# Two-layer model: sparse attention, state-space and pooling branches, gated feed-forward

A Trainium2 kernel in Tile, and a series of changes to it. Each change is traced through the code, then its result is given.

Most weights pass through one stream of slots of up to 1024 columns: the Sync queue fetches `raw`, Scalar rounds it to `whi`, Vector subtracts to get `wlo`, and TensorE multiplies both by activations kept as hi and lo halves. A full unit accumulates in a 512-column PSUM bank of its own, and its evacuation generator folds the two halves and frees the bank. Index scoring, attention, state-space, pooling and split work runs as generators stepped between slots under a credit budget, and `require` or `wait_for` on keys in `done` orders their code. Branch gates go to the eight-buffer `th` ring or to tiles that reuse another tag, `evac_proj` uses them up into `m`, and `split_task` turns `m` into `mh` for the output projection. Tile orders the engines and hands a tag's slot to the next tile once every access to the earlier one is finished.

## The inputs

The reference program's inputs, by name, type and shape:

~~~text
x: float32 [1, 256, 2048]
c: float32 [1, 2048]
positions: int32 [1, 256]
w_ada: float32 [2, 2048, 12288]
b_ada: float32 [2, 12288]
g_norm1: float32 [2, 2048]
g_norm2: float32 [2, 2048]
w_in: float32 [2, 2048, 2888]
g_q: float32 [2, 128]
g_k: float32 [2, 128]
a_re: float32 [2, 32, 64]
a_im: float32 [2, 32, 64]
b_re: float32 [2, 32, 64, 16]
b_im: float32 [2, 32, 64, 16]
c_re: float32 [2, 32, 16, 64]
c_im: float32 [2, 32, 16, 64]
d_skip: float32 [2, 512]
log_dt: float32 [2, 32]
w_glu: float32 [2, 512, 512]
w_pool: float32 [2, 4, 128, 128]
pool_scale: float32 [2, 512]
p_a: float32 [2, 1024, 2048]
p_b: float32 [2, 512, 2048]
p_c: float32 [2, 512, 2048]
w_gate: float32 [2, 3, 2048, 2048]
b_gate: float32 [2, 3, 2048]
w_out: float32 [2, 2048, 2048]
w_up: float32 [2, 2048, 11008]
conv_w: float32 [2, 3, 5504]
conv_b: float32 [2, 5504]
w_down: float32 [2, 5504, 2048]
~~~

## The kernel

This version passes the check below. Parts that the changes do not touch are left out, as marked.

~~~python
import math
from contextlib import ExitStack
from types import SimpleNamespace
import numpy as np
import concourse.bass as bass
import concourse.tile as tile
from concourse import mybir
F32 = mybir.dt.float32
F32R = mybir.dt.float32r
I32 = mybir.dt.int32
AF = mybir.ActivationFunctionType
OP = mybir.AluOpType
AX = mybir.AxisListType
PSUM = bass.MemoryType.PSUM
DEPTH = 2
D = 2048
T = 256
KT = D // 128
H = 8
HI = 8
DI = 64
WB = 512
DFF = 5504
FT = DFF // 128
FA = 22
TOPK = 64
EPS = 1e-6
NEG = -1e30
MARK = -3e38
OFF = -2e38
SCALE = 128 ** -0.5
WINDOWS = (2, 4, 8, 16)
KVW = 64 + 8 + 128 + 128
SLOT = 1024
NRAW, NHI, NLO, NADA, APRE = 4, 4, 3, 4, 4
FREE = "free"
_P, _Q = {}, {}
# ... lines 38 to 44 left out
PW = sum(w for _, w in _P.values())
QW = sum(w for _, w in _Q.values())
C_ID, C_ONE, C_FREQ, C_POOL, C_SEL = 0, 128, 256, 272, 336
CW = 337
def _parts(value, bits, n):
    out, rest = [], value
    for _ in range(n - 1):
        e = math.floor(math.log2(abs(rest)))
        q = 2.0 ** (e - bits + 1)
        p = math.floor(rest / q) * q
        out.append(p)
        rest -= p
    return out + [float(np.float32(rest))]
FREQ = (500000.0 ** (-np.arange(16) * (2.0 / 32))).astype(np.float32)
PIO2 = _parts(math.pi / 2, 12, 4)
LN2 = _parts(math.log(2.0), 14, 2)
MAGIC = 1.5 * 2.0 ** 23
FIRST = 48
ADA_PLAN = ((0, 18), (8, 34), (18, 50), (30, 66), (48, 66), (140, 128), (204, 160), (296, 192), (460, 296), (580, 320), (670, 356), (770, 384))
ADA = [(0, [(1, t), (0, t)], 2 if t < 4 else 4, True) for t in (0, 2, 4, 8, 12)]
for _l in range(DEPTH):
    if _l:
        ADA += [(_l, [(p, t + j) for j in (0, 4) for p in (1, 0)], 4, False) for t in (0, 8)]
    ADA += [(_l, [(2, t) for t in range(0, 16, 4)], 4, not _l)]
    ADA += [(_l, [(p, t + j) for j in (0, 4) for p in (4, 3)], 4, not _l or t == 0) for t in (0, 8)]
    ADA += [(_l, [(5, t) for t in range(0, 16, 4)], 4, False)]
EARLY = ("oa", "big8", "qiT", "u", "m2k0", "m2k1", "pt0", "pt1")
class Unit:
    def __init__(self, nk, rhs, evac, after=None, full=False):
        self.nk, self.rhs, self.evac, self.full = nk, rhs, evac, full
        self.cnt, self.ps, self.bank = 0, None, None
        self.after, self.before = after, False
        if after:
            after.before = True
class Pools:
    def __init__(self, early, late):
        self.early, self.late = early, late
    def tile(self, shape, dtype, name, tag, bufs=1):
        pool = self.early if tag in EARLY else self.late
        return pool.tile(shape, dtype, name=name, tag=tag, bufs=bufs)
class Kernel:
    def __init__(self, ctx, tc, a):
        self.tc, self.nc, self.a = tc, tc.nc, a
        nc = self.nc
        self.cpool = ctx.enter_context(tc.tile_pool(name="cpool", bufs=1))
        self.spool = ctx.enter_context(tc.tile_pool(name="spool", bufs=1))
        self.hpool = ctx.enter_context(tc.tile_pool(name="hpool", bufs=1))
        self.epool = ctx.enter_context(tc.tile_pool(name="epool", bufs=1))
        self.psum = ctx.enter_context(tc.tile_pool(name="psum", bufs=1, space=PSUM))
        self.slots = []
        self.tasks, self.low, self.evacs, self.fresh = [], [], [], []
        self.done = set()
        self.credit = 0.0
        self.acredit = 0.0
        self.banks = list(range(8))
        self.left = 0
        self.raw, self.hi, self.lo = {}, {}, {}
        self.slot_no = 0
        self.ada_tiles, self.ada_next, self.ada_on_pe = {}, 0, True
        dpool = ctx.enter_context(tc.tile_pool(name="dpool", bufs=1, space=bass.MemoryType.DRAM))
        self.x_save = dpool.tile([128, KT, T], F32, name="x_save")
        ctx.enter_context(tc.manual_schedule())
    @staticmethod
    def size(ap):
        n = 1
        for s in ap.shape[1:]:
            n *= s
        return n
    def tt(self, out, a, b, op):
        self.credit -= 0.069 + 1.04e-3 * self.size(out)
        self.nc.vector.tensor_tensor(out, a, b, op=op)
    def stt(self, out, a, s, b, op0, op1):
        self.credit -= (0.069 if isinstance(s, float) else 0.13) + 1.04e-3 * self.size(out)
        self.nc.vector.scalar_tensor_tensor(out, a, s, b, op0=op0, op1=op1)
    def ts(self, out, a, s1, s2, op0, op1=None):
        self.credit -= 0.069 + 0.7e-3 * self.size(out)
        if op1 is None:
            self.nc.vector.tensor_scalar(out, a, s1, None, op0=op0)
        else:
            self.nc.vector.tensor_scalar(out, a, s1, s2, op0=op0, op1=op1)
    def vcopy(self, out, a):
        self.credit -= 0.069 + 0.7e-3 * self.size(out)
        self.nc.vector.tensor_copy(out, a)
    def act(self, out, a, func, bias=0.0, scale=1.0, accum_out=None):
        self.acredit -= 0.2 + 0.833e-3 * self.size(out)
        if accum_out is None:
            self.nc.scalar.activation(out, a, func, bias=bias, scale=scale)
        else:
            self.nc.scalar.activation(out, a, func, bias=bias, scale=scale, accum_out=accum_out)
    def mm(self, out, lhsT, rhs, start=True, stop=True):
        self.nc.tensor.matmul(out, lhsT, rhs, start=start, stop=stop)
    def spawn(self, gen, provides=(), low=False):
        (self.low if low else self.tasks).append((gen, provides))
    def spawn_evac(self, gen):
        self.fresh.append(gen)
    def step_evacs(self):
        for g in list(self.evacs):
            try:
                next(g)
            except StopIteration:
                self.evacs.remove(g)
        self.evacs += self.fresh
        self.fresh = []
    def step_task(self, t, force=False):
        while force or (self.credit > 0 and self.acredit > -1.0):
            try:
                if next(t[0]) is None:
# ... lines 152 to 155 left out
    def step(self):
        self.step_evacs()
        for t in list(self.low):
            self.step_task(t, force=self.ada_on_pe)
        for t in list(self.tasks):
            self.step_task(t)
    def require(self, *keys):
        for key in keys:
            n = 0
            while key not in self.done:
                self.step_evacs()
                for t in self.tasks + self.low:
                    if key[0] in t[1] or n > 20:
                        self.step_task(t, force=True)
                n += 1
                assert n < 1000, key
    def finish(self):
        self.slot_no += 10000
        while self.tasks or self.low or self.evacs or self.fresh:
            self.step_evacs()
            for t in self.tasks + self.low:
                self.step_task(t, force=True)
        self.slot_no -= 10000
    def wait_for(self, *keys):
        for key in keys:
            while key not in self.done:
                yield None
    def bank(self):
        i = self.banks.pop(0)
        return i, self.psum.tile([128, 512], F32, name=f"b{i}", tag=f"b{i}")
    def take_bank(self, left=None):
        while len(self.banks) <= (self.left if left is None else left):
            yield None
        return self.bank()
    def free_bank(self, i):
        if i is not None:
            self.banks.append(i)
    def mm_bank(self):
        n = 0
        while not self.banks:
            self.step_evacs()
            n += 1
            if n > 20:
                for t in self.tasks:
                    self.step_task(t, force=True)
            assert n < 1000
        return self.bank()
    def freeing(self, gen, banks):
        for v in gen:
            if v == FREE:
                self.banks += banks
                banks = []
            else:
                yield v
        self.banks += banks
    def fold(self, ps, tile):
        if ps.shape[1] == T:
            return ps
        x = tile()
        self.act(x, ps[:, T:], AF.Copy)
        yield None
        self.tt(x, x, ps[:, :T], OP.add)
        yield FREE
        yield None
        return x
    def add_scaled(self, x, ps, scale):
        for i in range(ps.shape[1] // T):
            self.stt(x, ps[:, i * T:(i + 1) * T], scale, x, OP.mult, OP.add)
    def fold_tile(self, tag, bufs):
        return lambda: self.epool.tile([128, T], F32, name="fo", tag=tag, bufs=bufs)
    def stream(self, slots, pre=None):
        n = len(self.slots)
        for src, emit in slots:
            self.slots.append(SimpleNamespace(src=src, w=src.shape[1], emit=emit, pre=pre))
            pre = None
        return n
    def block_slots(self, src, blocks):
        assert src.shape[0] == -(-len(blocks) // 8)
        parts = [blocks[i:i + 8] for i in range(0, len(blocks), 8)]
        return [(src[p, :, :len(bl) * 128], self.block_emitter(bl)) for p, bl in enumerate(parts)]
    def stream_blocks(self, src, blocks, pre=None):
        return self.stream(self.block_slots(src, blocks), pre)
    def block_emitter(self, bl):
        def emit(hi, lo):
            for j, (u, k) in enumerate(bl):
                self.block(u, k, hi[:, j * 128:(j + 1) * 128], lo[:, j * 128:(j + 1) * 128])
        return emit
    def block(self, u, k, hi, lo):
        x = u.rhs(k)
        first, last = u.cnt == 0, u.cnt == u.nk - 1
        u.cnt += 1
        if first:
            if u.after:
                ps = u.after.bank[1]
            else:
                u.bank = self.mm_bank()
                ps = u.bank[1]
            u.ps = ps if u.full else ps[:, T:] if u.after else ps[:, :T]
        ps = u.ps
        if u.full:
            self.nc.tensor.matmul(ps, hi, x, start=first, stop=False, skip_group_check=True)
            self.nc.tensor.matmul(ps[:, T:], lo, x[:, :T], start=False, stop=last, skip_group_check=True)
            if last:
                self.spawn_evac(self.freeing(u.evac(ps), [u.bank[0]]))
            return
        ops = [(hi, x[:, :T]), (lo, x[:, :T]), (hi, x[:, T:])]
        if not first:
            ops.reverse()
        shared = bool(u.after or u.before)
        for i, (w, r) in enumerate(ops):
            self.nc.tensor.matmul(ps, w, r, start=first and i == 0 and not u.after,
                                  stop=last and i == 2 and not u.before, skip_group_check=shared)
        if last:
            self.spawn_evac(self.freeing(u.evac(ps), [] if u.before else [(u.after or u).bank[0]]))
    def fetch(self, s):
        if s < len(self.slots):
            o = self.slots[s]
            self.raw[s] = self.spool.tile([128, SLOT], F32, name="raw", tag="raw", bufs=NRAW)
            self.nc.sync.dma_start(self.raw[s][:, :o.w], o.src)
    def make_hi(self, s):
        if s < len(self.slots):
            o = self.slots[s]
            self.hi[s] = self.spool.tile([128, SLOT], F32R, name="whi", tag="whi", bufs=NHI)
            self.act(self.hi[s][:, :o.w], self.raw[s][:, :o.w], AF.Copy)
    def make_lo(self, s):
        if s < len(self.slots):
            o = self.slots[s]
            self.lo[s] = self.spool.tile([128, SLOT], F32R, name="wlo", tag="wlo", bufs=NLO)
            self.tt(self.lo[s][:, :o.w], self.raw.pop(s)[:, :o.w], self.hi[s][:, :o.w].bitcast(F32), OP.subtract)
            self.fetch(s + NRAW)
    def run_stream(self):
        n = len(self.slots)
        for s in range(n):
# ... lines 289 to 291 left out
            self.make_lo(s + NLO - 1)
            if o.pre:
                o.pre()
            o.emit(self.hi.pop(s), self.lo.pop(s))
            self.credit = max(min(self.credit + 2.6 * o.w / SLOT, 2.0), -2.0)
# ... lines 297 to 299 left out
    def start_stream(self):
        for s in range(NHI - 1):
            self.make_hi(s)
        for s in range(NLO - 1):
            self.make_lo(s)
    def exp(self, pool, out, x, w):
        tmp = pool.tile([128, 6, w], F32, name="ftmp", tag="prod")
# ... lines 307 to 335 left out
    def sincos(self, pool, sin, cos, x, w):
        tmp = pool.tile([128, 7, w], F32, name="ftmp", tag="prod")
# ... lines 338 to 386 left out
    def ada_fetch(self, upto):
        while self.ada_next < upto:
            i = self.ada_next
            pool, bufs = self.ada_ring if i < 64 and i % (NADA + APRE) < APRE else (self.cpool, NADA)
            t = pool.tile([128, 1024], F32, name="adaw", tag="adaw", bufs=bufs)
# ... lines 392 to 394 left out
    def ada_group(self, i0, l, chunks, wt, on_pe, ahead, last):
        def mine(i, n):
            self.ada_fetch(min(i + n, last))
            return [self.ada_tiles.pop(i + j) for j in range(n)]
# ... lines 399 to 415 left out
        else:
            for g in range(m):
                acc = self.cpool.tile([128, 512], F32, name="acc", tag="acc", bufs=1)
# ... lines 419 to 442 left out
        acc = self.cpool.tile([128, 512], F32, name="acc", tag="acc", bufs=1)
# ... lines 444 to 457 left out
    def ada_columns(self, acc, wt):
        b, ps = yield from self.take_bank()
        for j in range(wt):
            self.nc.tensor.transpose(ps[:, j * 128:(j + 1) * 128], acc[:, j * 128:(j + 1) * 128], self.ident)
        yield None
        return b, ps[:, :128 * wt].rearrange("p (j s) -> p j s", j=wt)
    def ada_done(self, l, part, t, x):
        n = x.shape[1]
        ts = slice(16 * part + t, 16 * part + t + n)
        self.tt(self.mod[l][:, ts], x, self.vec(l, "b_ada")[:, ts], OP.add)
        self.done |= {("mod", l, part, t + j) for j in range(n)}
    def ada_task(self, lo, hi, ahead, last):
        i = sum(2 * wt * len(chunks) for _, chunks, wt, _ in ADA[:lo])
        for l, chunks, wt, on_pe in ADA[lo:hi]:
            yield from self.ada_group(i, l, chunks, wt, on_pe, ahead, last)
            i += 2 * wt * len(chunks)
    def ada_early(self, n):
        return n > np.interp(self.slot_no, *zip(*ADA_PLAN))
    def load_lvecs(self, l):
        self.lvecs = self.cpool.tile([128, QW], F32, name="lvecs", tag="lvecs", bufs=1)
        self.nc.scalar.dma_start(self.lvecs, self.a["lvecs"][l])
    def need_mod(self, l, part):
        self.slot_no += 10000
        self.require(*[("mod", l, part, t) for t in range(KT)])
        self.slot_no -= 10000
    def vec(self, l, name):
        if name in _P:
            o, w = _P[name]
            return self.vecs[:, l, o:o + w]
        o, w = _Q[name]
        return self.lvecs[:, o:o + w]
    def sq_acc(self, x, n):
        sq = self.epool.tile([128, T], F32, name="sq", tag="sq", bufs=3)
        self.act(sq, x, AF.Square)
        yield None
        if n == 0:
            self.sqa = self.cpool.tile([128, T], F32, name="sqa", tag="sqa", bufs=1)
# ... lines 495 to 499 left out
    def rstd_row(self):
# ... lines 501 to 505 left out
        v = self.cpool.tile([128, 2], F32, name="rv", tag="rv", bufs=2)
# ... lines 507 to 511 left out
    def rsqrt(self, out, v, w):
        self.nc.gpsimd.tensor_tensor(out, v, self.mhalf.to_broadcast([128, w]), op=OP.pow)
    def norm(self, l, which, x):
        b, ps = self.rstd_row()
        rs = self.epool.tile([128, T], F32, name="rs", tag="rs", bufs=1)
        self.act(rs, ps[:, :T], AF.Copy)
        sh, sc = (0, 1) if which == 1 else (3, 4)
        self.hn = SimpleNamespace(
            l=l, x=x, rs=rs, first=(b, ps[:, :T]), sh=sh, sc=sc, n=0, gain=self.vec(l, "g1" if which == 1 else "g2"),
            g=self.cpool.tile([128, KT], F32, name="gsc", tag="gsc", bufs=2),
            h=self.hpool.tile([128, KT, 2 * T], F32R, name="h", tag="h", bufs=1))
    def hrhs(self, k):
        o = self.hn
        while o.n < min(k + 4, KT):
# ... lines 526 to 534 left out
            ts = [self.epool.tile([128, T], F32, name="nt", tag="nt", bufs=3) for _ in ks]
# ... lines 536 to 546 left out
    def wide_slots(self, src, unit):
        npc, _, per, w = src.shape
        return [(src[p].rearrange("p k w -> p (k w)"), self.wide_emitter(unit, p * per, per, w)) for p in range(npc)]
    def wide_emitter(self, unit, k0, n, w):
        per = 4 if unit.acc else KT
        def emit(hi, lo):
            if k0 % per == 0:
                unit.banks, unit.ps = zip(*[self.mm_bank() for _ in range(2)])
            for i in range(n):
                k = k0 + i
                x = self.hrhs(k)
                wh, wl = hi[:, i * w:(i + 1) * w], lo[:, i * w:(i + 1) * w]
                for t in range(2):
                    ps = unit.ps[t][:, :w]
                    xh = x[:, t * 128:(t + 1) * 128]
                    xl = x[:, T + t * 128:T + (t + 1) * 128]
                    self.mm(ps, xh, wh, start=k % per == 0, stop=False)
                    self.mm(ps, xh, wl, start=False, stop=False)
                    self.mm(ps, xl, wh, start=False, stop=k % per == per - 1)
            if (k0 + n) % per == 0:
                if unit.acc:
                    self.spawn_evac(self.partial(unit, k0 // per, unit.ps, unit.banks, w))
                else:
                    self.spawn_evac(unit.evac(unit.ps, unit.banks))
        return emit
    def partial(self, unit, c, ps, banks, w):
        for t in range(2):
            self.add_up(unit.acc[t][:, :w], ps[t][:, :w], c)
            self.free_bank(banks[t])
        if c == 3:
            yield from unit.evac(unit.acc, (None, None))
    def add_up(self, acc, ps, c):
        if c:
            self.tt(acc, acc, ps, OP.add)
        else:
            self.act(acc, ps, AF.Copy)
    def rope(self, x, nh, half, t):
        c, s = (self.cosq, self.sinq) if half == 16 else (self.cosi, self.sini)
        w = 2 * half
        pa = self.mx.tile([128, nh, w], F32, name="ra", tag="ra", bufs=1)
        pb = self.mx.tile([128, nh, w], F32, name="rb", tag="rb", bufs=1)
        def bc(tab, lo, hi):
            return tab[:, t, lo:hi].unsqueeze(1).to_broadcast([128, nh, hi - lo])
# ... lines 590 to 593 left out
    def evac_qi(self, ps, banks):
        st = self.st
        st.qiT = self.mx.tile([128, 4, T], F32, name="qiT", tag="qiT")
        xs = []
        for t in range(2):
            x = self.mx.tile([128, 8, DI], F32, name="qi", tag=f"m2k{t}")
# ... lines 600 to 614 left out
    def evac_kv(self, ps, banks):
        st = self.st
        mx = self.mx
        st.kT = mx.tile([128, T], F32, name="kT", tag="kT")
        st.kiT = mx.tile([128, T], F32, name="kiT", tag="kiT")
        st.v = mx.tile([128, 2, 128], F32, name="v", tag="v")
        st.wi = mx.tile([128, 2, HI], F32, name="wi", tag="wi")
        k = mx.tile([128, 2, 128], F32, name="k", tag="k")
        ki = mx.tile([128, 2, 2, DI], F32, name="ki", tag="ki")
        ss = mx.tile([128, 2], F32, name="ssk", tag="ssk")
# ... lines 625 to 649 left out
    def evac_q(self, c):
        def gen(ps, banks):
            st = self.st
            yield from self.wait_for(("q", st.l, 0) if c else ("qi", st.l))
            if c == 0:
                st.qT = self.mx.tile([128, H, T], F32, name="qT", tag="big8")
            ss = self.mx.tile([128, 2, 4], F32, name="ssq", tag="ssq", bufs=2)
            xs = []
            for t in range(2):
                x = self.mx.tile([128, 4, 128], F32, name="q", tag=f"m2k{t}")
# ... lines 660 to 682 left out
    def index_task(self, t):
# ... lines 684 to 688 left out
        sc = mx.tile([128, nk], F32, name="isc", tag=f"isc{t}")
        order = [h for r in range(2) for h in range(r, HI, 2)]
        for g in range(HI // per):
# ... lines 692 to 699 left out
            rl = mx.tile([128, 512], F32, name="rl", tag=f"pt{t}")
# ... lines 701 to 712 left out
        wk = [mx.tile([128, nk], F32, name="wk", tag=f"wk{i}{t}") for i in range(2)]
        m8 = mx.tile([128, 8], F32, name="m8", tag=f"m8{t}")
# ... lines 715 to 726 left out
    def attention_task(self, part):
# ... lines 728 to 731 left out
        if st.oa is None:
            st.oa = mx.tile([128, H, 2 * T], F32R, name="oa", tag="oa")
        for t in range(2):
# ... lines 735 to 737 left out
            for g in range(part, H // per, 2):
# ... lines 739 to 745 left out
                lg = mx.tile([128, per, nk], F32, name="lg", tag=f"m2k{part}")
                mxv = mx.tile([128, 3, per], F32, name="mxv", tag=f"mxv{part}")
# ... lines 748 to 762 left out
                pt = mx.tile([128, t + 1, per, 128], F32, name="pt", tag=f"pt{part}")
# ... lines 764 to 785 left out
    def evac_copy(self, name, j, dst, tag, c=None):
        def gen(ps):
            if getattr(self.st, dst, None) is None:
                setattr(self.st, dst, self.mx.tile([128, 4, T], F32, name=dst, tag=tag))
# ... lines 790 to 799 left out
    def move_p(self):
        st = self.st
        yield from self.wait_for(("qk", st.l, 0), ("qk", st.l, 1), *[("pa", st.l, j) for j in range(4)])
        st.p = self.mx.tile([128, 4, T], F32, name="p", tag="qiT")
# ... lines 804 to 807 left out
    def s5_prepare(self, l, mx):
        st = self.p5 = SimpleNamespace()
        def t(name, w=16):
            pool = self.cpool if name in ("r", "sn", "cs", "nsn") else mx
            return pool.tile([128, w], F32, name=name, tag="s_" + name, bufs=1)
        cp = [mx.tile([128, 16, 32], F32, name="cp", tag="cp", bufs=2) for _ in range(2)]
# ... lines 814 to 827 left out
        st.e0 = self.cpool.tile([128, 16, 2, 16], F32, name="e0", tag="e0", bufs=1)
        u1 = mx.tile([128, 16, 8], F32, name="e0a", tag="e0a")
# ... lines 830 to 860 left out
        st.cc = self.cpool.tile([128, 2, 16, 32], F32, name="cc", tag="cc", bufs=1)
        tmp = mx.tile([128, 16, 32], F32, name="ctmp", tag="e0t")
# ... lines 863 to 873 left out
    def s5_tables(self, pair):
        p5 = self.p5
        tbs = [self.mx.tile([128, 2, T], F32, name="tb", tag="tb", bufs=2) for _ in pair]
        prs = self.mx.tile([128, 2, 2, 128], F32, name="pr", tag="prod", bufs=2)
# ... lines 878 to 890 left out
    def s5_task(self):
# ... lines 892 to 894 left out
        for j in range(4):
            bp = mx.tile([128, 2, 128], F32, name="bp", tag="bp", bufs=2)
            self.nc.gpsimd.dma_start(bp, self.a["b_ssm"][l, :, j])
            yb, yp = yield from self.take_bank()
            for i0 in (0, 2):
# ... lines 900 to 910 left out
                for i, tb, (b, bu) in zip((i0, i0 + 1), tbs, bus):
                    p = mx.tile([128, 4, T], F32, name="prod", tag="prod", bufs=2)
                    ps.append(p)
                    self.tt(p[:, 0:2], bu, tb[:, 0:2], OP.mult)
                    self.tt(p[:, 2:4], bu, tb[:, ::-1], OP.mult)
# ... lines 916 to 928 left out
                    yield 1
                for n, (ci, qi) in enumerate(((0, 0), (0, 1), (1, 3), (1, 2))):
                    for i, p in zip((i0, i0 + 1), ps):
                        self.mm(yp[32 * i:32 * i + 32, :T], p5.cc[:, ci, 4 * j + i, :], p[:, qi], start=n == 0,
# ... lines 933 to 935 left out
            g, g2 = (self.epool.tile([128, T], F32, name="yt", tag="sq", bufs=3) for _ in range(2))
# ... lines 937 to 947 left out
        st.yh = mx.tile([128, 4, 2 * T], F32R, name="yh", tag="big8")
        yield from self.split([(st.u[:, j], st.yh[:, j, :T], st.yh[:, j, T:], None) for j in range(4)])
        self.done.add(("y", l))
    def split(self, parts):
        for i in range(len(parts) + 1):
            if i < len(parts):
# ... lines 954 to 961 left out
    def evac_glu(self, n):
        def gen(ps):
            st = self.st
            if n == 0:
                st.ob = self.mx.tile([128, 4, 2 * T], F32R, name="ob", tag="oa")
            t = self.epool.tile([128, T], F32, name="e1", tag=("sq", "nt")[n % 2], bufs=3)
            self.act(t, ps, AF.Tanh, scale=0.25)
            yield None
            self.stt(st.u[:, n], t, 1.0, st.u[:, n], OP.add, OP.mult)
            self.act(st.ob[:, n, :T], st.u[:, n], AF.Copy, scale=0.25)
            yield None
            self.stt(st.ob[:, n, T:], st.u[:, n], 0.25, st.ob[:, n, :T].bitcast(F32), OP.mult, OP.subtract)
            self.done.add(("ob", st.l, n))
        return gen
    def pool_task(self):
        st, mx, l = self.st, self.mx, self.st.l
        wps = []
        for g, win in enumerate(WINDOWS):
            yield from self.wait_for(("p", l, g))
            wps.append(mx.tile([128, 128], F32, name="wp", tag="wp", bufs=4))
# ... lines 982 to 984 left out
            while m < win:
                nx = self.epool.tile([128, T], F32, name="pw", tag="nt", bufs=3)
# ... lines 987 to 997 left out
        st.oc = mx.tile([128, 4, 2 * T], F32R, name="oc", tag="big8")
        pss = []
        for g in range(4):
            if g % 2 == 0:
                b, ps = yield from self.take_bank()
            pss.append((b, ps[:, g % 2 * T:][:, :T]))
            self.mm(pss[g][1], wps[g], st.p[:, g])
        yield None
        sc = self.vec(l, "pool_scale")
        for g, (_, ps) in enumerate(pss):
            self.act(st.oc[:, g, :T], ps, AF.Copy, scale=sc[:, g:g + 1])
        yield None
        for g, (b, ps) in enumerate(pss):
            self.stt(st.oc[:, g, T:], ps, sc[:, g:g + 1], st.oc[:, g, :T].bitcast(F32), OP.mult, OP.subtract)
            if g % 2:
                self.free_bank(b)
        self.done.add(("oc", l))
    def evac_gate(self, br, n):
        def gen(ps):
            st = self.st
            if br == 2:
                t = st.m[:, n]
            elif br == 1 and 8 <= n < 12:
                if n == 8:
                    st.th4 = self.mx.tile([128, 4, T], F32, name="th4", tag="qiT")
                t = st.th[br, n] = st.th4[:, n - 8]
            else:
                t = st.th[br, n] = self.epool.tile([128, T], F32, name="th", tag="th", bufs=8)
            x = yield from self.fold(ps, lambda: t)
            self.act(t, x, AF.Tanh, bias=st.bgh[:, 16 * br + n:16 * br + n + 1], scale=0.5)
            self.done.add(("th", st.l, br, n))
        return gen
    def evac_proj(self, br, n):
        def gen(ps):
            st = self.st
            x = yield from self.fold(ps, self.fold_tile("nt", 3))
            yield from self.wait_for(("th", st.l, br, n))
            if br == 2:
                self.stt(st.m[:, n], st.m[:, n], 1.0, x, OP.add, OP.mult)
            else:
                th = st.th.pop((br, n))
                self.stt(th, th, 1.0, x, OP.add, OP.mult)
                self.tt(st.m[:, n], st.m[:, n], th, OP.add)
            self.done.add(("m", br, st.l, n))
        return gen
    def layer(self, l):
        a = self.a
        st = SimpleNamespace(l=l, th={}, u=None, p=None, oa=None, bias={})
        hrhs = self.hrhs
        def start_mixer():
            if l > 0:
                self.require(*[("x", l - 1, n) for n in range(KT)])
                self.load_lvecs(l)
                self.norm(l, 1, self.x)
            self.left = 0
            self.st = st
        def open_mixer():
# ... lines 1055 to 1060 left out
            self.mx.late = self.mxs.enter_context(self.tc.tile_pool(name=f"mb{l}", bufs=1))
            if l == 0:
                self.spawn(self.move_p(), ("p",))
            st.bgh = self.mx.tile([128, 48], F32, name="bgh", tag="bgh")
            self.ts(st.bgh, self.vec(l, "b_gate"), 0.5, None, OP.mult)
            self.spawn(self.pool_task(), ("oc",))
            for t in range(2):
                self.spawn(self.index_task(t), ("idx", "qk"))
            for part in range(2):
                self.spawn(self.attention_task(part), ("oa", "lg", "oc"))
            self.spawn(self.s5_task(), ("y",))
        u_order = [(j, k) for k in range(KT) for j in range(4)]
        def narrow(c, name, acc):
            units = []
            for j in range(4):
                units.append(Unit(4, hrhs, self.evac_copy(name, j, acc, "u", c), after=units[-1] if j % 2 else None))
            src = a["w_u" if name == "u" else "w_p"][l, 2 * c:2 * c + 2]
            return self.block_slots(src, [(units[j], k) for j, k in u_order[16 * c:16 * c + 16]])
        def start_layer():
            start_mixer()
            part = self.mx.tile([128, 4, 2, 512], F32, name="part", tag="oa")
            for i in range(3):
                wide[i].acc = [part[:, i, t] for t in range(2)]
            wide[3].acc = [self.mx.tile([128, 512], F32, name="part", tag=f"pt{t}") for t in range(2)]
            st.pa = part[:, 3].rearrange("p t (j q) -> p (t j) q", q=T)
        wide = [SimpleNamespace(evac=e, acc=l == 0)
                for e in (self.evac_q(0), self.evac_q(1), self.evac_qi, self.evac_kv)]
        sq0, sq1, si, sk = (self.wide_slots(a[n][l], u) for n, u in zip(("w_q0", "w_q1", "w_qi", "w_kv"), wide))
        if l == 0:
            for c in range(4):
                r = slice(2 * c, 2 * c + 2)
                su = narrow(c, "u", "u")
                n = self.stream([s for i in range(2) for s in (su[i], si[r][i], sk[r][i])]
                                + sq0[r] + sq1[r] + narrow(c, "pa", "pa"), start_layer if c == 0 else None)
            self.slots[n + 1].pre = open_mixer
        else:
            units = []
            for j in range(4):
                units.append(Unit(KT, hrhs, self.evac_copy("u", j, "u", "u"), after=units[-1] if j % 2 else None))
            su = self.block_slots(a["w_u"][l], [(units[j], k) for j, k in u_order])
            for c in range(4):
                r = slice(2 * c, 2 * c + 2)
                self.stream(su[r] + si[r] + sk[r], start_mixer if c == 0 else None)
            self.slots[-5].pre = open_mixer
            self.stream(sq0 + sq1)
        def pool_projection():
            bl = []
            for j in range(4):
                u = Unit(KT, hrhs, self.evac_copy("p", j, "p", "qiT"), full=True)
                bl += [(u, k) for k in range(KT)]
            self.stream_blocks(a["w_p"][l], bl, pre=lambda: self.require(("qk", l, 0), ("qk", l, 1)))
        def src(attr, *keys):
            def rhs(k):
                self.require(*keys)
                return getattr(st, attr)[:, k]
            return rhs
        def gates(br, ns, pre=None):
            bl = []
            for n in ns:
                u = Unit(KT, hrhs, self.evac_gate(br, n), full=True)
                bl += [(u, k) for k in range(KT)]
            i0 = 16 * br + ns[0]
            self.stream_blocks(a["w_gate"][l, 2 * i0:2 * (i0 + len(ns))], bl, pre=pre)
        def proj(br, name, nk, rhs, ns, pre=None):
            bl = []
            for n in ns:
                u = Unit(nk, rhs, self.evac_proj(br, n), full=nk >= 8)
                bl += [(u, k) for k in range(nk)]
            p0 = ns[0] * nk // 8
            self.stream_blocks(a[name][l, p0:p0 + len(ns) * nk // 8], bl, pre=pre)
        def alloc_m():
            st.m = self.hpool.tile([128, KT, T], F32, name="m", tag="xm", bufs=1)
        every = list(range(KT))
        gates(2, every[:8], pre=alloc_m)
        if l > 0:
            pool_projection()
        gates(2, every[8:])
        oa = src("oa", ("oa", l, 0), ("oa", l, 1))
        if l == 0:
            gates(0, every[:8])
        proj(2, "p_c", 4, src("oc", ("oc", l)), every)
        if l == 0:
            proj(0, "p_a", 8, oa, every[:8])
        for g in range(0 if l else 4, 8):
            ns = every[2 * g:2 * g + 2]
            gates(0, ns)
            proj(0, "p_a", 8, oa, ns)
        def yrhs(k):
            self.require(("y", l))
            return st.yh[:, k]
        def obrhs(k):
            self.require(("ob", l, k))
            return st.ob[:, k]
        units = [Unit(4, yrhs, self.evac_glu(n)) for n in range(4)]
        gates(1, every[:10])
        self.stream_blocks(a["w_glu"][l], [(u, k) for u in units for k in range(4)])
        gates(1, every[10:12])
        proj(1, "p_b", 4, obrhs, every[:4])
        gates(1, every[12:])
        proj(1, "p_b", 4, obrhs, every[4:], pre=lambda: self.spawn(self.split_task(st), ("mh", "split")))
        def load_x():
            self.require(("split", l))
            self.x = self.hpool.tile([128, KT, T], F32, name="x", tag="xm", bufs=1)
            srcx = a["xT"] if l == 0 else self.x_save
            for g in range(4):
                self.nc.gpsimd.dma_start(self.x[:, 4 * g:4 * g + 4], srcx[:, 4 * g:4 * g + 4])
            self.need_mod(l, 2)
            gt = self.cpool.tile([128, KT], F32, name="gth", tag="gth", bufs=1)
            self.ts(gt, self.mod[l][:, 32:48], 0.5, None, OP.mult)
            st.gth = gt
        def mrhs(k):
            self.require(("mh", l, k))
            return st.mh[:, k]
        units = [Unit(KT, mrhs, self.evac_out(st, n), full=True) for n in range(KT)]
        order = self.out_order()
        bl = [(units[n], k) for n, k in order]
        n = self.stream_blocks(a["w_out"][l], bl)
        self.slots[n + 1].pre = load_x
        def open_ffn():
            self.require(*[("x1", l, n) for n in range(KT)])
            self.mxs.close()
            self.fx = ExitStack()
            self.fp = self.fx.enter_context(self.tc.tile_pool(name=f"fp{l}", bufs=1))
            self.norm(l, 2, self.x)
            st.hid = {}
        def hidrhs(k):
            self.require(("hid", l, k))
            return st.hid[k]
        ups = []
        for i in range(FT):
            p = SimpleNamespace(i=i)
            ua = Unit(KT, hrhs, self.evac_a(st, p), full=True)
            ub = Unit(KT, hrhs, self.evac_b(st, p), full=True)
            ups.append((ua, ub))
        def up(lo, hi, pre=None):
            bl = [(ups[i][e], k) for i, e, k in self.up_order(lo, hi)]
            return self.stream_blocks(a["w_up"][l, 4 * lo:4 * hi], bl, pre=pre)
        def down(lo, hi, name, final):
            units = [Unit(hi - lo, hidrhs, self.evac_down(st, n, final), full=True) for n in range(KT)]
            self.stream_blocks(a[name][l], [(units[n], k) for n, k in self.down_order(lo, hi)],
                               pre=lambda: self.need_mod(l, 5))
        def prepare():
            if l + 1 < DEPTH:
                self.spawn(self.s5_prepare(l + 1, self.fp), ("p5",))
        up(0, FA + 1, pre=open_ffn)
        n = len(self.slots)
        down(0, FA, "w_down_a", False)
        self.slots[n + 1].pre = prepare
        up(FA + 1, FT)
        down(FA, FT, "w_down_b", True)
    @staticmethod
    def out_order():
        o = [(n, k) for ks in (range(12), range(12, KT)) for n in range(4) for k in ks]
        return o + [(n, k) for n in range(4, KT) for k in range(KT)]
    @staticmethod
    def up_order(lo, hi):
        o = [(i, e, k) for k in range(KT) for i in (lo, lo + 1) for e in range(2)] if lo == 0 else []
        return o + [(i, e, k) for i in range(lo + (2 if o else 0), hi) for k in range(KT) for e in range(2)]
    @staticmethod
    def down_order(lo, hi):
        late = hi - 2
        o = [(n, k) for n in (0, 1) for k in range(lo, late)]
        o += [(n, k) for n in (0, 1) for k in range(late, hi)]
        return o + [(n, k) for n in range(2, KT) for k in range(lo, hi)]
    def split_task(self, st):
        l = st.l
        st.mh = self.hpool.tile([128, KT, 2 * T], F32R, name="mh", tag="h", bufs=1)
        for n in range(0, KT, 4):
            yield from self.wait_for(*[("m", 1, l, n + i) for i in range(4)])
            yield from self.split([(st.m[:, k], st.mh[:, k, :T], st.mh[:, k, T:], ("mh", l, k))
                                   for k in range(n, n + 4)])
        self.done.add(("split", l))
    def evac_out(self, st, n):
        def gen(ps):
            self.add_scaled(self.x[:, n], ps, st.gth[:, n:n + 1])
            yield FREE
            yield from self.sq_acc(self.x[:, n], n)
            self.done.add(("x1", st.l, n))
        return gen
    def evac_a(self, st, p):
        def gen(ps):
            l, i = st.l, p.i
            cw = self.vec(l, "conv_w")
            x = self.fp.tile([128, T], F32, name="fa", tag="fa", bufs=2)
            p.t = self.fp.tile([128, T], F32, name="ft", tag="ft", bufs=3)
            p.th = self.fp.tile([128, T], F32, name="fth", tag="fth", bufs=3)
            yield from self.fold(ps, lambda: x)
            self.act(p.t, x, AF.Identity, scale=cw[:, 3 * i + 2:3 * i + 3], bias=self.vec(l, "conv_b")[:, i:i + 1])
            yield None
            self.stt(p.t[:, 1:], x[:, :T - 1], cw[:, 3 * i + 1:3 * i + 2], p.t[:, 1:], OP.mult, OP.add)
            self.stt(p.t[:, 2:], x[:, :T - 2], cw[:, 3 * i:3 * i + 1], p.t[:, 2:], OP.mult, OP.add)
            self.act(p.th, p.t, AF.Tanh, scale=0.5)
            p.stage = True
        return gen
    def evac_b(self, st, p):
        def gen(ps):
            l, i = st.l, p.i
            x = yield from self.fold(ps, self.fold_tile("th", 8))
            while not getattr(p, "stage", False):
                yield None
            yield None
            hid = self.fp.tile([128, 2 * T], F32R, name="hid", tag="hid", bufs=23)
            self.stt(p.th, p.th, 1.0, p.t, OP.add, OP.mult)
            self.tt(p.t, p.th, x, OP.mult)
            self.act(hid[:, :T], p.t, AF.Copy, scale=0.5)
            yield None
# ... lines 1267 to 1282 left out
    def run(self):
        nc, a = self.nc, self.a
        self.const = self.cpool.tile([128, CW], F32, name="const")
        self.vecs = self.cpool.tile([128, DEPTH, PW], F32, name="vecs")
        cin = self.cpool.tile([128, KT], F32, name="cin")
        posi = self.cpool.tile([128, 2], I32, name="posi")
# ... lines 1289 to 1295 left out
        self.mhalf = self.cpool.tile([128, 1], F32, name="mhalf")
        nc.vector.memset(self.mhalf, -0.5)
        self.mod = [self.cpool.tile([128, 96], F32, name=f"mod{l}") for l in range(DEPTH)]
        self.cact = self.cpool.tile([128, KT], F32, name="cact")
# ... lines 1300 to 1304 left out
        self.x = self.hpool.tile([128, KT, T], F32, name="x", tag="xm", bufs=1)
# ... lines 1306 to 1309 left out
        pre = self.fx.enter_context(self.tc.tile_pool(name="pre", bufs=1))
# ... lines 1311 to 1327 left out
    def open_early(self, l):
        self.mxs = ExitStack()
        self.mx = Pools(self.mxs.enter_context(self.tc.tile_pool(name=f"ma{l}", bufs=1)), None)
# ... lines 1331 to 1339 left out
    def rope_tables(self, pre, posi):
        c = self.cpool
        posf = pre.tile([128, 2], F32, name="posf")
        self.vcopy(posf, posi)
        ang, sn, cs = (pre.tile([128, 2, 16], F32, name=n) for n in ("ang", "sn", "cs"))
# ... lines 1345 to 1349 left out
        self.cosq, self.sinq = (c.tile([128, 2, 32], F32, name=n) for n in ("cosq", "sinq"))
        self.cosi, self.sini = (c.tile([128, 2, 16], F32, name=n) for n in ("cosi", "sini"))
# ... lines 1352 to 1366 left out
def _nmajor(w):
    k, n = w.shape
    return _layout(w, [(i, j) for j in range(n // 128) for i in range(k // 128)])
def _wide(w, per):
    n = w.shape[1]
    npc = -(-KT // per)
    x = w.reshape(KT, 128, n)
    if npc * per != KT:
        x = np.concatenate([x, np.zeros((npc * per - KT, 128, n), w.dtype)])
    return np.ascontiguousarray(x.reshape(npc, per, 128, n).transpose(0, 2, 1, 3))
def _ada(w, chunks, wt, by_k):
    w = w.reshape(KT, 128, 6, 2048)
    x = np.stack([w[:, :, part, 128 * t:128 * (t + wt)] for part, t in chunks])
    x = x.transpose(1, 0, 2, 3) if by_k else x
    return x.reshape(-1, 8 // wt, 128, 128 * wt).transpose(0, 2, 1, 3).reshape(-1, 128, 1024)
def _cols(v):
    return v.reshape(-1, 128).T
# ... lines 1384 to 1426 left out
    def per_layer(fn, x):
        return np.stack([fn(x[l]) for l in range(DEPTH)])
# ... lines 1429 to 1444 left out
def program(arrays):
    import concourse.bacc as bacc
    nc = bacc.Bacc("TRN2", target_bir_lowering=False, num_devices=1)
    a = {n: nc.dram_tensor("in_" + n, v.shape, mybir.dt.from_np(v.dtype), kind="ExternalInput").ap()
         for n, v in arrays.items()}
    a["out"] = nc.dram_tensor("out", (128, KT, T), F32, kind="ExternalOutput").ap()
# ... lines 1451 to 1453 left out
def kernel(**inputs):
    from concourse.bass_utils import run_bass_kernel_spmd
    arrays = _arrays(inputs)
    nc = program(arrays)
    r = run_bass_kernel_spmd(nc, [{"in_" + n: v for n, v in arrays.items()}], core_ids=[0])
    y = r.results[0]["out"]
    return np.ascontiguousarray(y.transpose(1, 0, 2).reshape(D, T).T)[None]
~~~

## The check

Each version is built for the chip and then run in the instruction-level simulator with its race detector on. The run must end, and the outputs must be finite and agree with the reference within bounds. A version can fail by a data race (a PSUM bank conflict among them), a semaphore race, a deadlock, NaN or inf, wrong values, a read of memory that it has not written, or a refusal by the build. The simulator fills memory that was never written with NaN and refuses most reads of bytes that still belong to an earlier tile. Tile gives a tile its slot at its first write; tiles of one tag take their slots in the order in which the code first writes them, while other ready work may be reordered; a deadlock over slots is found when the kernel is built.

## Change 1, to the kernel above

~~~diff
--- before.py
+++ after.py
@@ -1021,6 +1021,10 @@
                 if n == 8:
                     st.th4 = self.mx.tile([128, 4, T], F32, name="th4", tag="qiT")
                 t = st.th[br, n] = st.th4[:, n - 8]
+            elif br == 1 and 12 <= n < 14:
+                if n == 12:
+                    st.th2 = self.mx.tile([128, 2, T], F32, name="th2", tag="m2k0")
+                t = st.th[br, n] = st.th2[:, n - 12]
             else:
                 t = st.th[br, n] = self.epool.tile([128, T], F32, name="th", tag="th", bufs=8)
             x = yield from self.fold(ps, lambda: t)
~~~

The gate tiles of branch 1 for n = 12 and 13 move from the th ring to a new two-part tile, th2, under tag m2k0. Two things are to be checked: whether every access to the earlier m2k0 tiles, lg included, can finish without waiting on work behind th2's first write, and whether evac_proj has read both halves of th2 before mxs.close().

Tag `m2k0` is in `EARLY` and has one buffer. Its earlier tiles are `qi` and `q` for t = 0 and `lg` of attention part 0; once `lg` is written, the other two have given the slot up. `lg` leads to `st.oa`, and every p_a projection goes through `src("oa", ("oa", l, 0), ("oa", l, 1))`. All p_a slots stand in the stream before `gates(1, every[:10])`, while `th2` is first written by `fold`'s Copy for n = 12. `th2` feeds only `st.m`, so each `lg` access finishes without it. At 2 × 256 × 4 = 2048 bytes per partition, `th2` is as large as `q`.

`evac_proj` pops `st.th2[:, 0]` or `st.th2[:, 1]`, uses it in `self.stt` and `self.tt`, and then adds `("m", 1, l, n)`. `split_task` waits for keys 12 to 15 before it splits that group. `mrhs` requires `("mh", l, k)` for all sixteen k, and each `evac_out` adds `("x1", l, n)` after that. `open_ffn` requires every x1 key before `self.mxs.close()`, so both halves are read while the pool is open.

Verdict: it passes the check.

Result: the version passed the check.

## Change 2, on top of change 1

~~~diff
--- before.py
+++ after.py
@@ -238,7 +238,24 @@
     def block_emitter(self, bl):
         def emit(hi, lo):
             for j, (u, k) in enumerate(bl):
-                self.block(u, k, hi[:, j * 128:(j + 1) * 128], lo[:, j * 128:(j + 1) * 128])
+                if not u.full:
+                    self.block(u, k, hi[:, j * 128:(j + 1) * 128], lo[:, j * 128:(j + 1) * 128])
+            later = []
+            for j, (u, k) in enumerate(bl):
+                if u.full:
+                    x = u.rhs(k)
+                    if u.cnt == 0:
+                        u.bank = self.mm_bank()
+                        u.ps = u.bank[1]
+                    self.nc.tensor.matmul(u.ps, hi[:, j * 128:(j + 1) * 128], x, start=u.cnt == 0, stop=False,
+                                          skip_group_check=True)
+                    u.cnt += 1
+                    later.append((u, j, x, u.cnt == u.nk))
+            for u, j, x, last in later:
+                self.nc.tensor.matmul(u.ps[:, T:], lo[:, j * 128:(j + 1) * 128], x[:, :T], start=False, stop=last,
+                                      skip_group_check=True)
+                if last:
+                    self.spawn_evac(self.freeing(u.evac(u.ps), [u.bank[0]]))
         return emit
     def block(self, u, k, hi, lo):
         x = u.rhs(k)
@@ -250,14 +267,8 @@
             else:
                 u.bank = self.mm_bank()
                 ps = u.bank[1]
-            u.ps = ps if u.full else ps[:, T:] if u.after else ps[:, :T]
+            u.ps = ps[:, T:] if u.after else ps[:, :T]
         ps = u.ps
-        if u.full:
-            self.nc.tensor.matmul(ps, hi, x, start=first, stop=False, skip_group_check=True)
-            self.nc.tensor.matmul(ps[:, T:], lo, x[:, :T], start=False, stop=last, skip_group_check=True)
-            if last:
-                self.spawn_evac(self.freeing(u.evac(ps), [u.bank[0]]))
-            return
         ops = [(hi, x[:, :T]), (lo, x[:, :T]), (hi, x[:, T:])]
         if not first:
             ops.reverse()
@@ -1156,12 +1167,14 @@
             self.require(("ob", l, k))
             return st.ob[:, k]
         units = [Unit(4, yrhs, self.evac_glu(n)) for n in range(4)]
-        gates(1, every[:10])
+        gates(1, every[:12])
         self.stream_blocks(a["w_glu"][l], [(u, k) for u in units for k in range(4)])
-        gates(1, every[10:12])
+        gates(1, every[12:14])
         proj(1, "p_b", 4, obrhs, every[:4])
-        gates(1, every[12:])
-        proj(1, "p_b", 4, obrhs, every[4:], pre=lambda: self.spawn(self.split_task(st), ("mh", "split")))
+        gates(1, every[14:15])
+        proj(1, "p_b", 4, obrhs, every[4:8], pre=lambda: self.spawn(self.split_task(st), ("mh", "split")))
+        gates(1, every[15:])
+        proj(1, "p_b", 4, obrhs, every[8:])
         def load_x():
             self.require(("split", l))
             self.x = self.hpool.tile([128, KT, T], F32, name="x", tag="xm", bufs=1)
~~~

Each slot now issues the hi matmuls of its full units before their lo matmuls, and branch 1 interleaves gates and p_b projections differently. Two things are to be checked: whether mm_bank can serve a unit opening mid-slot before one ending there spawns its evacuation, and whether split_task's first write of mh, under tag h, needs nothing from gates(1, every[15:]), which reads h.

The hi pass calls `self.mm_bank()` at `u.cnt == 0`; `spawn_evac` comes in the lo pass. Gates (16 blocks) and p_a units (8) end on slot boundaries. Only `down_order` ends and opens full units within one eight-block slot, at most two ending and one opening, so three banks of eight serve it.

`mh` and `h` share tag h with `bufs=1`. `split_task` is spawned in the first of the two slots of `every[4:8]`. Its first keys, m 0 to 3, come from `every[:4]`, which stands before gate 14, so with credit left it writes `mh` in the step of that slot. Gate 15's two slots follow, and their 32 matmuls read `h`.

The halves of `mh` are filled on Scalar and Vector, strict FIFO queues by the Trainium skill's TensorE page. Behind them stands the next slot's `make_lo(s + NLO - 1)`, the lo tile of gate 15's second slot. `mh` waits for `h`, `h` for gate 15, gate 15 for that tile, the tile for `mh`. Its raw tile and the next three fill `NRAW` = 4, `m` keeps xm, and `x` gets no slot.

Verdict: it deadlocks.

Result: the version deadlocked.

~~~text
DeadlockException: Deadlock detected!
Tile x_6956 (needed by I-6957, InstDMACopy from kernel.py::1183) is waiting for a slot of tag 'xm' of pool 'hpool' (bufs=1); all of that tag's slots are held by m_2202.
Tile mh_6643 (needed by I-6644, InstActivation from kernel.py::131) is waiting for a slot of tag 'h' of pool 'hpool' (bufs=1); all of that tag's slots are held by h_181.
Tile raw_6656 (needed by I-6657, InstDMACopy from kernel.py::285) is waiting for a slot of tag 'raw' (without tag= or offset=, a tile's tag is its name) of pool 'spool' (bufs=4); all of that tag's slots are held by raw_6518, raw_6555, raw_6591, raw_6613.
If the tiles on a line above must be live at the same time, raise bufs= for their tag or give some of them another tag.
  line 1474, in kernel: nc = program(arrays)
[cut]
~~~

## Change 3, to the kernel above

~~~diff
--- before.py
+++ after.py
@@ -238,7 +238,24 @@
     def block_emitter(self, bl):
         def emit(hi, lo):
             for j, (u, k) in enumerate(bl):
-                self.block(u, k, hi[:, j * 128:(j + 1) * 128], lo[:, j * 128:(j + 1) * 128])
+                if not u.full:
+                    self.block(u, k, hi[:, j * 128:(j + 1) * 128], lo[:, j * 128:(j + 1) * 128])
+            later = []
+            for j, (u, k) in enumerate(bl):
+                if u.full:
+                    x = u.rhs(k)
+                    if u.cnt == 0:
+                        u.bank = self.mm_bank()
+                        u.ps = u.bank[1]
+                    self.nc.tensor.matmul(u.ps, hi[:, j * 128:(j + 1) * 128], x, start=u.cnt == 0, stop=False,
+                                          skip_group_check=True)
+                    u.cnt += 1
+                    later.append((u, j, x, u.cnt == u.nk))
+            for u, j, x, last in later:
+                self.nc.tensor.matmul(u.ps[:, T:], lo[:, j * 128:(j + 1) * 128], x[:, :T], start=False, stop=last,
+                                      skip_group_check=True)
+                if last:
+                    self.spawn_evac(self.freeing(u.evac(u.ps), [u.bank[0]]))
         return emit
     def block(self, u, k, hi, lo):
         x = u.rhs(k)
@@ -250,14 +267,8 @@
             else:
                 u.bank = self.mm_bank()
                 ps = u.bank[1]
-            u.ps = ps if u.full else ps[:, T:] if u.after else ps[:, :T]
+            u.ps = ps[:, T:] if u.after else ps[:, :T]
         ps = u.ps
-        if u.full:
-            self.nc.tensor.matmul(ps, hi, x, start=first, stop=False, skip_group_check=True)
-            self.nc.tensor.matmul(ps[:, T:], lo, x[:, :T], start=False, stop=last, skip_group_check=True)
-            if last:
-                self.spawn_evac(self.freeing(u.evac(ps), [u.bank[0]]))
-            return
         ops = [(hi, x[:, :T]), (lo, x[:, :T]), (hi, x[:, T:])]
         if not first:
             ops.reverse()
@@ -1152,11 +1163,11 @@
             self.require(("ob", l, k))
             return st.ob[:, k]
         units = [Unit(4, yrhs, self.evac_glu(n)) for n in range(4)]
-        gates(1, every[:10])
+        gates(1, every[:12])
         self.stream_blocks(a["w_glu"][l], [(u, k) for u in units for k in range(4)])
-        gates(1, every[10:12])
+        gates(1, every[12:14])
         proj(1, "p_b", 4, obrhs, every[:4])
-        gates(1, every[12:])
+        gates(1, every[14:])
         proj(1, "p_b", 4, obrhs, every[4:], pre=lambda: self.spawn(self.split_task(st), ("mh", "split")))
         def load_x():
             self.require(("split", l))
~~~

Each slot now issues the hi matmuls of its full units before their lo matmuls, and branch 1 runs gates 10 to 13 earlier. Two things are to be checked: whether the th ring's 8 buffers suffice for the gate tiles written before evac_proj releases any, and whether mm_bank can serve a unit opening mid-slot before one ending there spawns its evacuation.

For branch 1, `evac_gate` gives n = 0 to 7 the eight th buffers and n = 8 to 11 parts of `th4`; n = 12 takes a th tile again. Only `evac_proj` uses these tiles up, by `self.stt(th, th, 1.0, x, OP.add, OP.mult)` and a `self.tt` into `st.m` on Vector. `gates(1, every[12:14])` now precedes `proj(1, "p_b", 4, obrhs, every[:4])`, so gate 12 needs a ninth tile of eight.

Its first write is `fold`'s Copy on Scalar. `self.tt(x, x, ps[:, :T], OP.add)` reads that result and, with gate 13's two slots still ahead of p_b, enters Vector's queue before any p_b evacuation. The Trainium skill's TensorE page calls both queues strict FIFO. The Copy waits for a buffer, the buffer for `evac_proj`, `evac_proj` for the add, the add for the Copy. Later hi tiles stand behind the Copy, so four raw buffers stay held; `m` keeps xm, and `load_x` gets no `x`.

Gates end on slot boundaries. In `down_order` at most two units end where one opens, three of eight banks, so `mm_bank` serves each opening.

Verdict: it deadlocks.

Result: the version deadlocked.

~~~text
DeadlockException: Deadlock detected!
Tile x_6957 (needed by I-6958, InstDMACopy from kernel.py::1177) is waiting for a slot of tag 'xm' of pool 'hpool' (bufs=1); all of that tag's slots are held by m_2202.
Tile th_6447 (needed by I-6448, InstActivation from kernel.py::131) is waiting for a slot of tag 'th' (without tag= or offset=, a tile's tag is its name) of pool 'epool' (bufs=8); all of that tag's slots are held by th_5471, th_5534, th_5592, th_5679, th_5759, th_5818, th_5882, th_5942.
Tile raw_6484 (needed by I-6485, InstDMACopy from kernel.py::285) is waiting for a slot of tag 'raw' (without tag= or offset=, a tile's tag is its name) of pool 'spool' (bufs=4); all of that tag's slots are held by raw_6367, raw_6398, raw_6426, raw_6461.
[cut]
~~~

## Change 4, to the kernel above

~~~diff
--- before.py
+++ after.py
@@ -98,6 +98,7 @@
         self.acredit = 0.0
         self.banks = list(range(8))
         self.left = 0
+        self.high_first = True
         self.raw, self.hi, self.lo = {}, {}, {}
         self.slot_no = 0
         self.ada_tiles, self.ada_next, self.ada_on_pe = {}, 0, True
@@ -238,7 +239,26 @@
     def block_emitter(self, bl):
         def emit(hi, lo):
             for j, (u, k) in enumerate(bl):
-                self.block(u, k, hi[:, j * 128:(j + 1) * 128], lo[:, j * 128:(j + 1) * 128])
+                if not u.full:
+                    self.block(u, k, hi[:, j * 128:(j + 1) * 128], lo[:, j * 128:(j + 1) * 128])
+            todo = []
+            for j, (u, k) in enumerate(bl):
+                if u.full:
+                    x = u.rhs(k)
+                    if u.cnt == 0:
+                        u.bank = self.mm_bank()
+                        u.ps = u.bank[1]
+                    u.cnt += 1
+                    todo.append((u, j, x, u.cnt))
+            for i, high in enumerate((True, False) if self.high_first else (False, True)):
+                for u, j, x, cnt in todo:
+                    out, w, r = (u.ps, hi, x) if high else (u.ps[:, T:], lo, x[:, :T])
+                    self.nc.tensor.matmul(out, w[:, j * 128:(j + 1) * 128], r, start=i == 0 and cnt == 1,
+                                          stop=i == 1 and cnt == u.nk, skip_group_check=True)
+                    if i == 1 and cnt == u.nk:
+                        self.spawn_evac(self.freeing(u.evac(u.ps), [u.bank[0]]))
+            if todo:
+                self.high_first = not self.high_first
         return emit
     def block(self, u, k, hi, lo):
         x = u.rhs(k)
@@ -250,14 +270,8 @@
             else:
                 u.bank = self.mm_bank()
                 ps = u.bank[1]
-            u.ps = ps if u.full else ps[:, T:] if u.after else ps[:, :T]
+            u.ps = ps[:, T:] if u.after else ps[:, :T]
         ps = u.ps
-        if u.full:
-            self.nc.tensor.matmul(ps, hi, x, start=first, stop=False, skip_group_check=True)
-            self.nc.tensor.matmul(ps[:, T:], lo, x[:, :T], start=False, stop=last, skip_group_check=True)
-            if last:
-                self.spawn_evac(self.freeing(u.evac(ps), [u.bank[0]]))
-            return
         ops = [(hi, x[:, :T]), (lo, x[:, :T]), (hi, x[:, T:])]
         if not first:
             ops.reverse()
@@ -1152,11 +1166,11 @@
             self.require(("ob", l, k))
             return st.ob[:, k]
         units = [Unit(4, yrhs, self.evac_glu(n)) for n in range(4)]
-        gates(1, every[:10])
+        gates(1, every[:12])
         self.stream_blocks(a["w_glu"][l], [(u, k) for u in units for k in range(4)])
-        gates(1, every[10:12])
+        gates(1, every[12:14])
         proj(1, "p_b", 4, obrhs, every[:4])
-        gates(1, every[12:])
+        gates(1, every[14:])
         proj(1, "p_b", 4, obrhs, every[4:], pre=lambda: self.spawn(self.split_task(st), ("mh", "split")))
         def load_x():
             self.require(("split", l))
~~~

Full units now issue a slot's hi and lo matmuls as two passes whose order alternates by slot, and branch 1 runs gates 10 to 13 earlier. Two things are to be checked: whether a unit opened by a lo matmul on ps[:, T:] gets correct sums in both bank halves, and whether the th ring's 8 buffers suffice for gate tiles written before evac_proj releases any.

With `high_first` False, a unit's opening matmul is the lo one, on `ps[:, T:]` with `start` true. By the Trainium skill's PSUM page it clears the written bits of the whole 2 KiB bank, all 512 columns, and sets those of columns 256 to 511. The hi pass has `start` false: its first matmul for the unit overwrites columns 0 to 255 and adds to the rest, and later ones add everywhere. Each unit has its own bank, and its evacuation is spawned in the second pass, so both halves are right.

Gates n = 0 to 7 of branch 1 fill the eight th buffers, and 8 to 11 lie in `th4`. `gates(1, every[12:14])` now stands before the first p_b group, whose `evac_proj` makes the first release, so gate 12 asks for a ninth buffer.

`fold`'s Copy for gate 12 therefore stops on Scalar. Its `self.tt(x, x, ps[:, :T], OP.add)` is queued on Vector ahead of every p_b `self.stt`, and the same page calls these queues strict FIFO. Copy, release, `evac_proj` and add wait in a circle. Hi tiles behind the Copy leave all four raw buffers held; `m` holds xm, and `x` never starts.

Verdict: it deadlocks.

Result: the version deadlocked.

~~~text
DeadlockException: Deadlock detected!
Tile x_6957 (needed by I-6958, InstDMACopy from kernel.py::1180) is waiting for a slot of tag 'xm' of pool 'hpool' (bufs=1); all of that tag's slots are held by m_2202.
Tile th_6447 (needed by I-6448, InstActivation from kernel.py::132) is waiting for a slot of tag 'th' (without tag= or offset=, a tile's tag is its name) of pool 'epool' (bufs=8); all of that tag's slots are held by th_5471, th_5534, th_5592, th_5679, th_5759, th_5818, th_5882, th_5942.
Tile raw_6484 (needed by I-6485, InstDMACopy from kernel.py::288) is waiting for a slot of tag 'raw' (without tag= or offset=, a tile's tag is its name) of pool 'spool' (bufs=4); all of that tag's slots are held by raw_6367, raw_6398, raw_6426, raw_6461.
[cut]
~~~
